# A change to a kernel

A Trainium2 kernel in raw Bass. Each change is traced through the code before it is run; then its result is given, and at the end why.

## The inputs

From the reference program:

~~~python
D_MODEL = 1024
BATCH = 1
SEQ = 512
DEPTH = 1
RWKV_HEADS = 8
RWKV_HEAD = 64
RWKV_WIDTH = RWKV_HEADS * RWKV_HEAD
DECAY_LORA = 64
AAA_LORA = 64
GATE_LORA = 128
RWKV_COLS = 3 * RWKV_WIDTH + DECAY_LORA + AAA_LORA + GATE_LORA
RWKV_SPLITS = [RWKV_WIDTH, 2 * RWKV_WIDTH, 3 * RWKV_WIDTH,
               3 * RWKV_WIDTH + DECAY_LORA, 3 * RWKV_WIDTH + DECAY_LORA + AAA_LORA]
DECAY_SCALE = 0.606531
LN_X_EPS = 64e-5
ATT_HEADS = 8
ATT_HEAD = 64
ATT_WIDTH = ATT_HEADS * ATT_HEAD
ATT_COLS = 3 * ATT_WIDTH
MOBA_BLOCK = 256
MOBA_TOPK = 3
Q_BLOCK = 128
ROPE_THETA = 10000.0
GATE_COLS = 2 * D_MODEL
IN_COLS = RWKV_COLS + ATT_COLS + GATE_COLS
N_GROUPS = 4
EXPERTS_PER_GROUP = 8
N_EXPERTS = N_GROUPS * EXPERTS_PER_GROUP
EXPERT_TOPK = 2
D_EXPERT = D_MODEL // 2
NORM_EPS = 1e-6
NEG_INF = -1e30
kernel_name = 'hybrid_rwkv7_moba_hmoe'
~~~

The reference program's inputs, by name, type and shape:

~~~text
x: float32 [1, 512, 1024]
c: float32 [1, 1024]
w_ada: float32 [1, 1024, 6144]
b_ada: float32 [1, 6144]
ln1_g: float32 [1, 1024]
ln2_g: float32 [1, 1024]
w_in: float32 [1, 1024, 5376]
mu_shift: float32 [1, 1792]
w0: float32 [1, 512]
w_lora_up: float32 [1, 64, 512]
a0: float32 [1, 512]
a_lora_up: float32 [1, 64, 512]
g_lora_up: float32 [1, 128, 512]
k_k: float32 [1, 512]
k_a: float32 [1, 512]
r_k: float32 [1, 8, 64]
lnx_g: float32 [1, 512]
lnx_b: float32 [1, 512]
q_norm_g: float32 [1, 64]
k_norm_g: float32 [1, 64]
w_br_rwkv: float32 [1, 512, 1024]
w_br_moba: float32 [1, 512, 1024]
w_out: float32 [1, 1024, 1024]
w_rg: float32 [1, 1024, 4]
b_rg: float32 [1, 4]
w_re: float32 [1, 1024, 32]
b_re: float32 [1, 32]
w1: float32 [1, 32, 1024, 512]
w3: float32 [1, 32, 1024, 512]
w2: float32 [1, 32, 512, 1024]
~~~

## The kernel

This version passes the check below. Parts that the changes do not touch are left out, as marked.

~~~python
import numpy as np
import concourse.bass as bass
from concourse import mybir
from contextlib import ExitStack
P = 128
SEQ, D = 512, 1024
TT = SEQ // P
KT = D // P
HD = 64
HEADS = 8
W = HEADS * HD
CT = W // P
RW_COLS, ATT_COLS = 3 * W + 256, 3 * W
CH = 64
# ... lines 15 to 17 left out
NEXP, GROUPS, EPG = 32, 4, 8
DE = D // 2
SLOTS = 64
# ... lines 21 to 42 left out
    half = HD // 2
# ... lines 44 to 60 left out
    return np.ascontiguousarray(np.concatenate([np.asarray(v, np.float32) for v in parts.values()], 1)), at
# ... lines 62 to 64 left out
VEC_COLS = sum(k for _, k in VECS)
def hybrid_layer(nc, A, out):
# ... lines 67 to 70 left out
    with ctx:
        def sem(name):
            return ctx.enter_context(nc.semaphore(name))
        def pool_of(stack):
            return lambda name, shape, dt=f32: stack.enter_context(nc.sbuf_tensor(name, shape, dt))
# ... lines 76 to 78 left out
        NADA = 6
# ... lines 80 to 88 left out
        mod = keep("mod", [P, 8, 512])
        x = keep("x", [P, TT, D])
        banks = [ctx.enter_context(nc.psum_tensor(f"banks{i}", [P, 2, 512], f32)) for i in range(4)]
        bank = [banks[i // 2][:, i % 2, :] for i in range(8)]
# ... lines 93 to 95 left out
        ident = const("ident")
# ... lines 97 to 99 left out
        hT = sb("hT", [P, KT, SEQ])
# ... lines 101 to 103 left out
        qkv = sb("qkv", [P, TT, 3 * W])
# ... lines 105 to 119 left out
        ada_turn = ADA_ORDER.index
        def ada_rows_of(n):
# ... lines 122 to 127 stand in the diff
        lora_g = xs[7]
        decay_end = sb("decay_end", [P, CT, NCH])
# ... lines 130 to 135 left out
        INV, INVT = ([group_part(k, at, 256) for k in range(NG)] for at in (1024, 1280))
        PP, XX, WU, HH = ([group_part(k, at, n) for k in range(NG)] for at, n in ((1536, 256), (1792, 256), (2048, 512), (2560, 256)))
# ... lines 138 to 156 left out
        ada_buf = sb("ada_buf", [P, NADA, 512])
        first.close()
        NSLOT = 3
        w_ring = keep("w_ring", [P, 5, KT * DE])
        picked = keep("picked", [P, 2, D])
        xT = keep("xT", [P, KT, 2 * SLOTS])
# ... lines 163 to 173 left out
        W1_IN = [w_ab[:, :], w_tok[:, 1, :], w_ring[:, 4, :]]
        W3_IN = [w_tok[:, 0, :], w_ring[:, 1, :], w_qkv[:, :]]
        W2_IN = [w_ring[:, 2, :], w_ring[:, 3, :], w_ring[:, 0, :]]
# ... lines 177 to 192 stand in the diff
        spare = rt[:, 996:997]
        steps = rt[:, 772:772 + NEXP * (SEQ // SLOTS - 1)].rearrange("p (n s) -> p n s", s=SEQ // SLOTS - 1)
        pass_tmp = rt[0:1, 756:772]
        values = rt[:, 1024:1024 + 2 * TT * 2 * NEXP].rearrange("p (k t c n) -> p (k t) c n", k=2, t=TT, c=2)
# ... lines 197 to 209 left out
        LAST_PAIR, LAST = NEXP // 2 - 1, NEXP - 1
        s_const, s_x, s_vecs, turned_dve = sem("s_const"), sem("s_x"), sem("s_vecs"), sem("turned_dve")
        s_bias2, ada_used, s_ada2 = sem("s_bias2"), sem("ada_used"), sem("s_ada2")
        ring_in = [sem(f"ring_in{i}") for i in range(NRING + 5)]
        ada_ld = [sem(f"ada_ld{i}") for i in range(NADA // 2)] + ring_in[5:8]
        ada_in, ada_mm, ada_out = sem("ada_in"), sem("ada_mm"), sem("ada_out")
# ... lines 216 to 221 left out
        dve_chain, pool_chain = sem("dve_chain"), sem("pool_chain")
        s_done = sem("s_done")
        br_a, br_v, br_mm = sem("br_a"), sem("br_v"), sem("br_mm")
        mg_mm, mg_sig, mg_v, out_mm, x2_done = sem("mg_mm"), sem("mg_sig"), sem("mg_v"), sem("out_mm"), sem("x2_done")
        s_gqk, ssq_qk, sqrt_qk, rstd_qk, rope_done = sem("s_gqk"), sem("ssq_qk"), sem("sqrt_qk"), sem("rstd_qk"), sem("rope_done")
        qk_mm, qk_a = sem("qk_mm"), sem("qk_a")
        s_mm, max_v, exp_a = sem("s_mm"), sem("max_v"), sem("exp_a")
        gn_done, rsum_v, rs_mm, rs_out = (sem(n) for n in ("gn_done", "rsum_v", "rs_mm", "rs_out"))
        cut_a, cut_v = sem("cut_a"), sem("cut_v")
        pt_mm, pt_a, pv_mm, pv_out = sem("pt_mm"), sem("pt_a"), sem("pv_mm"), sem("pv_out")
        s_ln2, s_route_w, ssq2, var2, h2_v = (sem(n) for n in (
            "s_ln2", "s_route_w", "ssq2", "var2", "h2_v"))
        h2_stored, h2t_mm, h2t_a, logit_mm, picks_v, rank_mm = (sem(n) for n in (
# ... lines 235 to 240 stand in the diff
            "up_mm", "silu_done", "hid_v", "ht_mm", "ht_a", "w2_mm"))
        y_v, rows_cut_a, rows_cut_v, prod_mm, prod_v = sem("y_v"), sem("rows_cut_a"), sem("rows_cut_v"), sem("prod_mm"), sem("prod_v")
        ov_now, ov_ready, ov_in, ov_rows, ov_xt, ov_xe = (sem(n) for n in (
            "ov_now", "ov_ready", "ov_in", "ov_rows", "ov_xt", "ov_xe"))
        ov_mm, ov_half, ov_hid, ov_ht, ov_hte, ov_y, ov_ys, ov_out = (sem(n) for n in (
# ... lines 246 to 248 left out
        past = sem("past")
        s_lora_w, s_act_in = sem("s_lora_w"), sem("s_act_in")
        lora_mm, prep_mm, prep_a = sem("lora_mm"), sem("prep_mm"), sem("prep_a")
        scan_done, eprev_in = sem("scan_done"), sem("eprev_in")
        bonus_in, forms_done = sem("bonus_in"), sem("forms_done")
        turn_mm, turn_a, prep_done = sem("turn_mm"), sem("turn_a"), sem("prep_done")
# ... lines 255 to 269 stand in the diff
                   ZR: zr[:, 0:KT, :].rearrange("p k n -> p (k n)"), QF: qkv[:, :, :].rearrange("p t n -> p (t n)"), MF: mod[:, :, :].rearrange("p a n -> p (a n)")}
# ... lines 271 to 277 stand in the diff
        BUF_OF = {(kind, n): v for kind, n, v in FIRST}
        NTH_OF = {(kind, n): sum(w == v for _, _, w in FIRST[:i]) + 1 for i, (kind, n, v) in enumerate(FIRST)}
        Z_N = [256] + [384] * 4
        MIX_AT = {("z", n): KT * sum(Z_N[:n]) for n in range(5)}
# ... lines 282 to 285 left out
        def first_view(kind, n):
            if kind == "ada":
                return flat_of[BUF_OF[kind, n]].rearrange("p (k n) -> p k n", k=KT)
            return flat_of[BUF_OF[kind, n]][:, 0:KT * mix_n(kind, n)].rearrange("p (k n) -> p k n", k=KT)
        def parts_view(kind, n):
            size, buf = KT * mix_n(kind, n), BUF_OF[kind, n]
            lo = part_of[buf][:, 0:size]
# ... lines 293 to 304 stand in the diff
        def slot_view(i, k=KT):
            return slot_flat(slot_of[i]).rearrange("p (k n) -> p k n", k=k)
# ... lines 307 to 310 left out
        NORM_AT = (1, 3)
        CUT_OF = {c[0]: n for n, c in enumerate(CUT)}
# ... lines 313 to 319 stand in the diff
            return tuple(slot_flat(v, ring_r, tokm_r).rearrange("p (k n) -> p k n", k=KT) for v in (CUT[CUT_OF[i]][1], slot_of[i]))
        h_hi, h_lo = x_r[:, :, :], hT_r[:, :, :]
        m_hi, m_lo = hT_r[:, :, :], zr_r[:, 0:KT, :]
# ... lines 323 to 337 left out
        def _(sp):
            for t in range(TT):
                sp.dma_start(x[:, t, :], A["x"][P * t:P * t + P, :]).then_inc(s_sum[t], 16)
# ... lines 341 to 348 stand in the diff
                    sp.dma_start(first_view(kind, n)[:, 4:KT, :], src[:, 4:KT, :]).then_inc(s_ada2, 16)
                    continue
                sp.dma_start(first_view(kind, n), src).then_inc(ring_in[buf], 16)
                if (kind, n) == ("ada", 3):
                    sp.dma_start(lora_wa[0:64, :], A["w_lora_up"]).then_inc(s_lora_w, 16)
                    sp.dma_start(lora_wa[64:128, :], A["a_lora_up"]).then_inc(s_lora_w, 16)
            sp.wait_ge(att_mm, 12)
            sp.dma_start(lora_g, A["g_lora_up"]).then_inc(s_lora_w, 16)
            def ada_pieces(first, last):
                for q in range(first, last):
# ... lines 359 to 365 stand in the diff
                    sp.wait_ge(items[before][1], items[before][2])
                if i == N_BEFORE_MERGE:
                    sp.wait_ge(gn_mm, 1)
                if i == N_BEFORE_MERGE + 2:
                    sp.wait_ge(gn_done, CT)
                    sp.dma_start(w_route[:, :, 0:GROUPS], A["w_rg"].rearrange("(k p) n -> p k n", p=P)).then_inc(s_route_w, 16)
# ... lines 372 to 379 left out
                if i == N_BEFORE_MERGE + 7:
                    sp.wait_ge(mg_mm, 2 * KT)
                    sp.dma_start(x[:, :, :], A["x"].rearrange("(t p) d -> p t d", p=P)).then_inc(s_x, 16)
                k, n = src.shape[1:]
                dst = slot_view(i)[:, 0:k, 0:n] if n <= 512 else slot_view(i, k)
                sp.dma_start(dst, src).then_inc(ring_in[slot_of[i]], 16)
                if i in (2, 4, 5, 6):
                    at = (2, 4, 5, 6).index(i)
# ... lines 388 to 439 stand in the diff
                    load_w2(e - 1)
            for e in (LAST - 1, LAST):
                sp.wait_ge(w2_mm, e - NSLOT + 1)
                landed = w2_part[e - LAST + 1]
                for q in range(len(landed)):
                    part = slice(4096 // len(landed) * q, 4096 // len(landed) * (q + 1))
# ... lines 446 to 461 left out
        MM_EVENTS = ["ab", "t0", "x"] + LEVELS + ["wu", "gh", "q"]
        V_EVENTS = ["me", "mo", "tt", "n0", "m0", "p1", "p2", "p3", "p4", "p5", "g", "q"]
        A_EVENTS = ["x", "nm1", "nm2", "nm3", "nm4", "m5", "wu", "h"]
        W13_BASE = tuple(2 * len(events) for events in (MM_EVENTS, V_EVENTS, A_EVENTS))
# ... lines 466 to 476 left out
        def _(act):
# ... lines 478 to 490 left out
            act.activation(rstd_rows, bank[7][:, :], ACT.Copy).then_inc(first_act, 1)
            def cut_hi(dst, src):
                act.activation(dst, src, ACT.Copy).then_inc(cut_a, 1)
            def cut_first(kind, n, half):
                if half == 0:
                    land(act, kind, n)
# ... lines 497 to 503 stand in the diff
            def cut_h(k):
                if k % 2:
                    act.wait_ge(turned_dve, KT + (k + 1) // 2)
# ... lines 507 to 509 left out
            for half in range(2):
                act.wait_ge(first_dve, 2 + half + 1)
                for k in range(4 * half, 4 * half + 4):
                    if k % 2 == 0:
                        modulated(k)
# ... lines 515 to 520 stand in the diff
                act.wait_ge(z_mm, j + 1)
                act.activation(zr[:, Z_TILES[j], :], z_bank(j)[:, :], ACT.Copy, scale=mu1[:, Z_TILES[j]:Z_TILES[j] + 1]).then_inc(z_scaled, 1)
            def turn_copy(ct, t):
                act.wait_ge(turn_mm, TT * ct + t + 1)
                act.activation(tokm[:, t, ct, :, :].rearrange("p a b -> p (a b)"), bank[7][:, :], ACT.Copy).then_inc(turn_a, 1)
# ... lines 526 to 565 left out
            for b in range(4):
                ct, kind, n = b - 1, "z" if b < 3 else "att", b + 2 if b < 3 else 0
# ... lines 568 to 622 left out
            for half in range(2):
                for ev in A_EVENTS:
# ... lines 625 to 627 left out
                    for k in range(NG):
# ... lines 629 to 636 left out
                        elif ev == "m5":
                            src, dst = a_[:, 256:512], INVT[k]
                        else:
                            src, dst = a_[:, :], group_part(k, 1024, 512, 8)
# ... lines 641 to 726 left out
            for k in range(KT):
                act.wait_ge(mg_v, KT + k + 1)
                if k == 0:
                    act.wait_ge(mg_mm, 2 * KT)
                cut_hi(m_hi[:, k, :], merged[:, k, :])
# ... lines 732 to 742 stand in the diff
            def norm_root(t):
                half_square(1, t)
                act.wait_ge(var2, t + 1)
                act.activation(ln_stat[:, 12 + t:13 + t], ln_stat[:, 8 + t:9 + t], ACT.Sqrt, scale=1.0 / D, bias=eps2).then_inc(ssq2, 1)
# ... lines 747 to 751 left out
            norm_root(1)
            store_h2(0)
            norm_root(2)
# ... lines 755 to 764 stand in the diff
            turned_h2(3, 0)
            turned_h2(3, 1)
# ... lines 767 to 799 left out
            def seq(ins):
                made[0] += 1
                ins.then_inc(pool_chain, 1)
                pool.wait_ge(pool_chain, made[0])
# ... lines 804 to 875 left out
        def _(dve):
            made = [0]
            def seq(ins):
                made[0] += 1
                ins.then_inc(dve_chain, 1)
                dve.wait_ge(dve_chain, made[0])
# ... lines 882 to 887 stand in the diff
            for g in range(4):
# ... lines 889 to 913 left out
            dve.wait_ge(turned_dve, KT)
            def cut_lo(dst, src, hi_, n):
                dve.wait_ge(cut_a, n)
                dve.tensor_tensor(dst, src, hi_.bitcast(f32), ALU.subtract).then_inc(cut_v, 1)
# ... lines 918 to 924 stand in the diff
                dve.wait_ge(first_dve, 2 + half + 1)
                for k in range(4 * half, 4 * half + 4):
# ... lines 927 to 940 stand in the diff
            dve.tensor_scalar(col["k_a1"], col["k_a"], -1.0, 1.0, ALU.mult, ALU.add).then_inc(first_dve, 1)
            dve.tensor_scalar(mu1, mu, -1.0, 1.0, ALU.mult, ALU.add).then_inc(first_dve, 1)
# ... lines 943 to 988 left out
            for b in range(4):
                ct, kind, n = b - 1, "z" if b < 3 else "att", b + 2 if b < 3 else 0
# ... lines 991 to 1191 left out
            shift2, a2 = (mod[:, i:i + 2, :].rearrange("p a n -> p (a n)") for i in (2, 4))
            dve.wait_ge(s_ln2, 16)
            dve.wait_ge(ada_out, 8)
            seq(dve.scalar_tensor_tensor(a2, a2, 1.0, ln2_bc, ALU.add, ALU.mult))
            dve.wait_ge(s_x, 16)
# ... lines 1197 to 1203 stand in the diff
                    dve.wait_ge(mg_v, 2 * KT)
                seq(dve.tensor_tensor(out_sc[:, j % 4, :], bank[4 + t][:, :], mod[:, n, :], ALU.mult))
                xx = x[:, t, 512 * n:512 * n + 512]
                dve.tensor_tensor(xx, xx, out_sc[:, j % 4, :], ALU.add).then_inc(x2_done, 1)
            def norm2(t):
                dve.wait_ge(ssq2, TT + 2 * t + 1)
                dve.tensor_tensor(ln_stat[:, 8 + t:9 + t], ln_stat[:, t:t + 1], ln_stat[:, 4 + t:5 + t], ALU.add).then_inc(var2, 1)
                dve.wait_ge(ssq2, TT + 2 * t + 2)
# ... lines 1212 to 1223 stand in the diff
            def const4(name, n=NEXP):
                return const(name)[:, 0:n].unsqueeze(1).to_broadcast([P, TT, n])
# ... lines 1226 to 1400 left out
        def _(pe):
# ... lines 1402 to 1411 left out
            def ada_columns(n):
                pe.wait_ge(ada_in, ada_turn(n) + 1)
# ... lines 1414 to 1428 stand in the diff
            mm.then_inc(first_turned, 1)
            pe.wait_ge(first_act, SPREAD_AT)
            for t in range(TT):
                mm = pe.transpose(bank[7][:, t * P:t * P + P], x[:, t, (KT - 1) * P:KT * P], ident)
# ... lines 1433 to 1445 stand in the diff
                return mm
            def z_part(j, ks):
                item = 0 if j < 2 else 1 + (j - 2) // 3
                at = P * (j if j < 2 else (j - 2) % 3)
                for k in ks:
                    if j == 0:
                        pe.wait_ge(cut_v, h_cut_count(k) + 1)
                    mm = three_passes(z_bank(j)[:, :], parts_view("z", item), (h_hi, h_lo), k, slice(at, at + P), slice(0, SEQ))
                return mm
# ... lines 1455 to 1471 left out
            def turn(ct, t):
# ... lines 1473 to 1480 left out
            def att_unit(u):
# ... lines 1482 to 1490 left out
                at = 256 * (u % 2)
                for k in range(KT):
# ... lines 1493 to 1511 stand in the diff
            pe.wait_ge(s_lora_w, 32)
            lora(0)
            for b in range(1, 4):
                pe.wait_ge(cut_v, z_cut_count(b + 1) + 2)
# ... lines 1516 to 1552 left out
            def forms(half, k):
# ... lines 1554 to 1557 left out
                for j in range(2):
                    ct = 2 * (k % 2) + j
                    for f in range(4):
                        for odd, c in ((0, 0), (1, 1), (0, 1), (1, 0)):
                            rows, toks = slice(HD * odd, HD * odd + HD), slice(P * sc + CH * c, P * sc + CH * c + CH)
# ... lines 1563 to 1566 left out
            def solve_step(half, k, ev):
                a_, b_ = bank[2 * k], bank[2 * k + 1]
                sc = 2 * half + k // 2
                for i in range(4):
                    ct, odd = head_of(k, i)
                    hc, at = slice(HD * odd, HD * odd + HD), slice(CH * i, CH * i + CH)
                    for c in range(2):
                        rows = slice(CH * c, CH * c + CH)
# ... lines 1575 to 1594 left out
                    for c in range(2):
                        rows, other = slice(CH * c, CH * c + CH), slice(CH * (1 - c), CH * (1 - c) + CH)
# ... lines 1597 to 1711 left out
            def scores(u):
# ... lines 1713 to 1716 left out
                rows = [slice(HD * odd, HD * odd + HD) for odd in range(2)]
# ... lines 1718 to 1794 left out
            def turn_h2(t):
                for n in range(2):
                    pe.wait_ge(h2_v, 2 * t + n + 1)
                    if t:
                        pe.wait_ge(h2t_a, 2 * t - 1 + n)
                    for k in range(4 * n, 4 * n + 4):
# ... lines 1801 to 1833 stand in the diff
            logits(1)
# ... lines 1835 to 1841 stand in the diff
            pe.matmul(ranks, const("before"), PICKS[:, :, :], start=True, stop=False)
            for s in range(1, TT):
                mm = pe.matmul(bank[1][:, NEXP * s:TT * NEXP], ones, PICKS[:, 0:TT - s, :], start=False, stop=(s == TT - 1))
            mm.then_inc(rank_mm, 1)
# ... lines 1846 to 1852 stand in the diff
                mm.then_inc(slots_mm, 1)
# ... lines 1854 to 1859 left out
            pe.wait_ge(slots_v, 1)
# ... lines 1861 to 1867 stand in the diff
                return mm
            def turn_rows_over():
# ... lines 1870 to 1880 stand in the diff
                for k in range(4):
                    mm = pe.transpose(bank[4][:, SLOTS * k:SLOTS * k + SLOTS], hid[:, k:DE:4], ident[0:SLOTS, 0:SLOTS])
                return mm
            def down(c, ks=range(4)):
                w2 = w2_view(W2_IN[c])
# ... lines 1886 to 1896 left out
            def row_products(e):
                for q in (2 * e - 6, 2 * e - 5):
# ... lines 1899 to 1906 left out
                    onto = pair_hot[p % 2][:, P * t:P * t + P]
                    for n in range(2):
                        pe.matmul(product_banks(q)[:, n, :], onto, rows_hi[:, 512 * n:512 * n + 512], start=True, stop=False)
                        mm = pe.matmul(product_banks(q)[:, n, :], onto, rows_lo[:, 512 * n:512 * n + 512], start=False, stop=True)
                    mm.then_inc(prod_mm, 1)
# ... lines 1912 to 1928 stand in the diff
                pe.wait_ge(hid_v, e + 1)
                turn_hid().then_inc(ht_mm, 1)
            def second_product(e):
# ... lines 1932 to 1938 stand in the diff
                for q in range(pieces):
# ... lines 1940 to 1942 left out
                mm.then_inc(w2_mm, 1)
# ... lines 1944 to 1981 left out
            onto = pair_hot[LAST_PAIR % 2].bitcast(f32)
            for n in range(2):
# ... lines 1984 to 1991 stand in the diff
    from concourse import mybir as _mybir
    from concourse.bass_utils import run_bass_kernel_spmd as _run
    nc = _bacc.Bacc("TRN2", target_bir_lowering=False, num_devices=1, dynamic_dma_scratch_size=4096)
    arrays, A = {}, {}
    for name in _INS:
# ... lines 1997 to 1999 left out
        A[name] = nc.dram_tensor(f"in_{name}", a.shape, _mybir.dt.from_np(a.dtype), kind="ExternalInput").ap()
    arrays["in_vecs"] = _np.ascontiguousarray(_np.concatenate(
        [_np.asarray(inputs[n]).reshape(-1)[:k * P].reshape(k, P).T for n, k in VECS], axis=1))
    A["vecs"] = nc.dram_tensor("in_vecs", (P, VEC_COLS), _mybir.dt.float32, kind="ExternalInput").ap()
    w_in = _np.asarray(inputs["w_in"])[0]
# ... lines 2005 to 2012 stand in the diff
    out = nc.dram_tensor("out", (SEQ, D), _mybir.dt.float32, kind="ExternalOutput").ap()
    hybrid_layer(nc, A, out)
    r = _run(nc, [arrays], core_ids=[0])
    return r.results[0]["out"].reshape(1, SEQ, D)
~~~

## The check

Each version is built for the chip and then run in the instruction-level simulator with its race detector on. The run must end, and the outputs must be finite and agree with the reference within bounds. A version can fail by a data race, a semaphore race, a deadlock, NaN or inf, wrong values, a read of memory that it has not written, or a refusal by the build. The simulator fills memory that was never written with NaN and refuses most reads of bytes that still belong to an earlier tile.

## Change 1, to the kernel above

~~~diff
--- before.py
+++ after.py
@@ -122,6 +122,7 @@
             t, i = ((2, 2), (2, 3), (3, 2), (3, 1))[ada_turn(n)]
             return tokm[:, t, i, :, :].rearrange("p a b -> p (a b)")
         row_heads = small[:, 56:57]
+        warm = hT[:, 0, 0:P]
         xp = [ring[:, 2, i, :] for i in range(8)]
         xs = [mod[:, i, :] for i in range(8)]
         lora_wa = tokm[:, 3, 3, :, :].rearrange("p a b -> p (a b)")
@@ -177,16 +178,22 @@
         w13_view = lambda flat: flat.rearrange("p (k n) -> p k n", k=KT)
         w2_view = lambda flat: flat.rearrange("p (k n) -> p k n", k=4)
         h2 = W3_IN[2].rearrange("p (t n) -> p t n", t=TT)
-        h2T = (ada_buf[:, 0:4, :], picked[:, :, :].rearrange("p b (a n) -> p (b a) n", n=SEQ))
+        first_w1 = (ada_buf[:, :, :].rearrange("p k n -> p (k n)"), mod[:, 4:6, :].rearrange("p k n -> p (k n)"))
         ys = mod[0:SLOTS, 2:6, :].rearrange("p (b a) n -> p b (a n)", b=2)
         rt_at = CONST_AT["causal2"][0]
         rt = consts[:, rt_at:rt_at + 1920]
         rt2 = mod[:, 0:2, :].rearrange("p a n -> p (a n)")
         NR = GROUPS + NEXP
+        xT_flat = xT[:, :, :].rearrange("p k n -> p (k n)")
+        h2T_low = picked[:, :, :].rearrange("p b (a n) -> p (b a) n", n=SEQ)
+        h2T_high = [ap.rearrange("p (k n) -> p k n", k=4) for ap in (
+            xT_flat[:, 0:512], xT_flat[:, 512:1024], rt[:, 1024:1536], qkv.rearrange("p t n -> p (t n)")[:, 4096:4608])]
+        h2T = lambda t, k: h2T_low[:, k, P * t:P * t + P] if k < 4 else h2T_high[t][:, k - 4, :]
         w_route, b_route = rt[:, 0:KT * NR].rearrange("p (k n) -> p k n", n=NR), rt[:, 288:288 + NR]
         L = rt[:, 324:324 + TT * NR].rearrange("p (t n) -> p t n", n=NR)
         stats = [rt[:, 468 + 4 * i:472 + 4 * i] for i in range(20)]
         ln_stat = rt[:, 548:564]
+        square_sc = rt[:, 1408:1920]
         gsel, gtmp = (rt[:, 564 + 16 * i:580 + 16 * i].rearrange("p (t n) -> p t n", n=GROUPS) for i in range(2))
         counts, over, over_to, over_from = (rt[:, 596 + 32 * i:628 + 32 * i] for i in range(4))
         ones32 = rt[:, 724:756]
@@ -235,6 +242,8 @@
             "h2_stored", "h2t_mm", "h2t_a", "logit_mm", "picks_v", "rank_mm"))
         exp_in, exp_out, fresh_v, slots_v, slots_mm, gather_v = (sem(n) for n in (
             "exp_in", "exp_out", "fresh_v", "slots_v", "slots_mm", "gather_v"))
+        s_first_w1 = sem("s_first_w1")
+        out_count = lambda j: j + 1 + (1 if j >= TT + 2 else 0)
         w1_in, w3_in, w2_in = ([sem(f"{n}_in{c}") for c in range(NSLOT)] for n in ("w1", "w3", "w2"))
         rows_in, xt_mm, xt_a = [sem(f"rows_in{b}") for b in range(2)], sem("xt_mm"), sem("xt_a")
         up_mm, silu_done, hid_v, ht_mm, ht_a, w2_mm = (sem(n) for n in (
@@ -255,15 +264,15 @@
         solve_mm, solve_v, solve_a = ([sem(f"{n}{k}") for k in range(NG)] for n in ("solve_mm", "solve_v", "solve_a"))
         w13_in = (solve_mm, solve_v, solve_a)
         w2_part = ((w1_in[0], w1_in[2]), (w1_in[1], w3_in[0], w3_in[1], w3_in[2]))
-        IN_PARTS = (NSLOT, *range(NEXP - 4, NEXP))
+        IN_PARTS = (*range(NSLOT, NSLOT + 4), *range(NEXP - 4, NEXP))
         whole_before = lambda e: sum(i % NSLOT == e % NSLOT and i not in IN_PARTS for i in range(min(e, NEXP)))
-        parts_before = lambda e: sum(i % NSLOT == e % NSLOT for i in IN_PARTS if i < e)
-        w1_count = lambda e: 16 * whole_before(e) + (48 if e % NSLOT == 2 else 0)
-        w3_count = lambda e: 16 * whole_before(e) + (48 if e % NSLOT == 1 else 0)
+        parts_count = lambda e: sum(16 if i == NSLOT else 32 for i in IN_PARTS if i <= e and i % NSLOT == e % NSLOT)
+        w1_count = lambda e: 16 * whole_before(e) + (16 if e % NSLOT == 2 else 0)
+        w3_count = lambda e: 16 * whole_before(e) + (16 if e % NSLOT else 0)
         W2_PART_BASE = tuple(tuple((w1_count if s is w1_in[c] else w3_count)(NEXP // NSLOT * NSLOT + NSLOT + c) for s in row for c in range(NSLOT) if s in (w1_in[c], w3_in[c])) for row in w2_part)
         chain_mm, chain_v, s_de2, out_y, out_a = sem("chain_mm"), sem("chain_v"), sem("s_de2"), sem("out_y"), sem("out_a")
         gn_mm, gn_v, gn_a = sem("gn_mm"), sem("gn_v"), sem("gn_a")
-        w_ada = A["w_ada"].rearrange("(k p) n -> p k n", p=P)
+        w_ada = A["w_ada"].rearrange("b p (k n) -> b p k n", k=KT)
         R0, R1, R2, T0, ZR, QF, MF = 0, 1, 2, 3, 5, 6, 7
         flat_of = {R0: ring[:, 0, :, :].rearrange("p k n -> p (k n)"), R1: ring[:, 1, :, :].rearrange("p k n -> p (k n)"),
                    R2: ring[:, 2, :, :].rearrange("p k n -> p (k n)"), T0: tokm[:, 0:2, :, :, :].rearrange("p t c a b -> p (t c a b)"),
@@ -271,7 +280,7 @@
         part_of = {R0: ring_r[:, 0, :, :].rearrange("p k n -> p (k n)"), R1: ring_r[:, 1, :, :].rearrange("p k n -> p (k n)"),
                    T0: tokm_r[:, 0:2, :, :].rearrange("p t c q n -> p (t c q n)"),
                    QF: mid_r[:, 2 * CT * SEQ:], MF: mod_r[:, :, :].rearrange("p a n -> p (a n)")}
-        FIRST = [("ada", 0, R1), ("ada", 2, T0), ("z", 0, R0), ("ada", 1, ZR), ("z", 1, QF), ("ada", 3, R2), ("z", 2, R1), ("z", 3, R0), ("z", 4, QF),
+        FIRST = [("ada", 0, R1), ("ada", 2, T0), ("z", 0, R0), ("z", 1, QF), ("ada", 1, ZR), ("ada", 3, R2), ("z", 2, R1), ("z", 3, R0), ("z", 4, QF),
                  ("att", 0, R1), ("att", 1, R0), ("att", 2, MF), ("att", 3, R1), ("att", 4, R0), ("att", 5, MF)]
         FREE_FOR = {("z", 1): (first_act, TT), ("z", 2): (ada_mm, 1), ("z", 3): (z_mm, 2), ("z", 4): (z_mm, 5), ("att", 0): (z_mm, 8),
                     ("att", 1): (z_mm, 11), ("att", 3): (att_mm, 2), ("att", 4): (att_mm, 4), ("att", 5): (att_mm, 6)}
@@ -293,12 +302,13 @@
             hi = part_of[buf][:, 4096 - 2048:4096] if kind == "att" else part_of[MF][:, 0:size] if buf == R0 else part_of[T0][:, 0:size] if buf == R1 else part_of[QF][:, 3072:3072 + size]
             return tuple(f.rearrange("p (k n) -> p k n", k=KT) for f in (hi, lo))
         items = []
-        w_gate = A["w_gate"].rearrange("(k p) n -> p k n", p=P)
+        blocks_of = lambda name, k: A[name].rearrange("b p (k n) -> b p k n", k=k)
+        w_gate = blocks_of("w_gate", KT)
         N_BEFORE_MERGE = len(items)
         for b, name in enumerate(("w_br_rwkv", "w_br_moba")):
-            items += [(A[name].rearrange("(k p) n -> p k n", p=P), mg_mm, KT * (b + 1))]
-            items += [(w_gate[:, :, D * b + 512 * j:D * b + 512 * j + 512], mg_mm, KT * b + 4 * (j + 1)) for j in range(2)]
-        items += [(A["w_out"].rearrange("(k p) n -> p k n", p=P)[:, :, 512 * j:512 * j + 512], out_mm, TT * (j + 1)) for j in range(2)]
+            items += [(blocks_of(name, CT)[0], mg_mm, KT * (b + 1))]
+            items += [(w_gate[2 * b + j], mg_mm, KT * b + 4 * (j + 1)) for j in range(2)]
+        items += [(blocks_of("w_out", KT)[j], out_mm, TT * (j + 1)) for j in range(2)]
         slot_of = [2, 4, 3, 0, 4, 1, 4, 0]
         nth_in_slot = [slot_of[:i].count(v) + 1 + sum(w == v for _, _, w in FIRST) for i, v in enumerate(slot_of)]
         last_in_slot = [max([j for j in range(i) if slot_of[j] == v], default=None) for i, v in enumerate(slot_of)]
@@ -313,7 +323,8 @@
         CUT_AFTER = {0: 1, KT - 2: 2, KT + 1: 3, KT + 5: 4}
         Z_CUTS = 2 * 5 + KT + 2 * 6
         z_cut_count = lambda n: 2 * n + (0, 4, KT)[min(n, 2)]
-        h_cut_count = lambda k: 2 + k + (2 if k >= 4 else 0)
+        z_half_count = lambda n, half: ((0, 6), (5, 7))[n][half] if n < 2 else z_cut_count(n) + half
+        h_cut_count = lambda k: k + (4 if k >= 4 else 1)
         att_cut_count = lambda n: z_cut_count(5) + 2 * n
         cut_count = lambda n: Z_CUTS + 2 * n + (KT if n == 5 else 0)
         def cut_views(i):
@@ -341,8 +352,9 @@
             for kind, n, buf in FIRST:
                 if (kind, n) in FREE_FOR:
                     sp.wait_ge(*FREE_FOR[kind, n])
-                src = w_ada[:, :, 512 * n:512 * n + 512]
-                if kind != "ada":
+                if kind == "ada":
+                    src = w_ada[n]
+                else:
                     src = A["w_mix"][:, MIX_AT[kind, n]:MIX_AT[kind, n] + KT * mix_n(kind, n)].rearrange("p (k n) -> p k n", k=KT)
                 if (kind, n) == ("ada", 2):
                     sp.dma_start(first_view(kind, n)[:, 0:4, :], src[:, 0:4, :]).then_inc(ring_in[buf], 16)
@@ -359,7 +371,7 @@
                     if q >= NADA:
                         sp.wait_ge(ada_used, q - NADA + 1)
                     n, k = 4 + q // KT, q % KT
-                    sp.dma_start(ada_buf[:, q % NADA, :], w_ada[:, k, 512 * n:512 * n + 512]).then_inc(ada_ld[q % NADA], 16)
+                    sp.dma_start(ada_buf[:, q % NADA, :], w_ada[n, :, k, :]).then_inc(ada_ld[q % NADA], 16)
             for i, (src, _, _) in enumerate(items):
                 before = last_in_slot[i]
                 if before is not None:
@@ -388,52 +400,47 @@
                     ada_pieces(ADA_Q[at - 1] if at else 0, ADA_Q[at])
             w1_src, w3_src = (A[n].rearrange("e (p k) n -> e p (k n)", k=KT) for n in ("w1", "w3"))
             w2_src = A["w2"].rearrange("e (p k) n -> e p (k n)", k=4)
-            def load_quarters(dst, src, landed):
-                for q in range(4):
-                    sp.dma_start(dst[:, 1024 * q:1024 * q + 1024], src[:, 1024 * q:1024 * q + 1024]).then_inc(landed, 16)
+            def load_half(dst, src, half, landed):
+                part = slice(2048 * half, 2048 * half + 2048)
+                sp.dma_start(dst[:, part], src[:, part]).then_inc(landed, 16)
             def load_w13_parts(e):
                 c = e % NSLOT
                 for q in range(4):
                     part = slice(1024 * q, 1024 * q + 1024)
                     sp.wait_ge(up_mm, 4 * (e - NSLOT) + q + 1)
-                    sp.dma_start(W1_IN[c][:, part], w1_src[e][:, part]).then_inc(w13_in[c][q], 16)
+                    if e > NSLOT:
+                        sp.dma_start(W1_IN[c][:, part], w1_src[e][:, part]).then_inc(w13_in[c][q], 16)
                     sp.dma_start(W3_IN[c][:, part], w3_src[e][:, part]).then_inc(w13_in[c][q], 16)
             def load_w13(e):
                 c = e % NSLOT
                 if e in IN_PARTS:
                     return load_w13_parts(e)
-                if e >= NSLOT:
-                    sp.wait_ge(up_mm, 4 * (e - NSLOT + 1))
-                if e == 2:
-                    load_quarters(W1_IN[c], w1_src[e], w1_in[c])
-                else:
-                    sp.dma_start(W1_IN[c], w1_src[e]).then_inc(w1_in[c], 16)
-                if e == 1:
-                    sp.wait_ge(out_mm, 2 * TT)
-                elif e == 2:
-                    load_w2(2)
-                    for b in range(2):
-                        sp.wait_ge(rows_in[b], 16)
-                    sp.wait_ge(h2t_mm, KT)
-                if e == 1:
-                    load_quarters(W3_IN[c], w3_src[e], w3_in[c])
-                else:
-                    sp.dma_start(W3_IN[c], w3_src[e]).then_inc(w3_in[c], 16)
+                sp.wait_ge(up_mm, 4 * (e - NSLOT + 1))
+                sp.dma_start(W1_IN[c], w1_src[e]).then_inc(w1_in[c], 16)
+                sp.dma_start(W3_IN[c], w3_src[e]).then_inc(w3_in[c], 16)
             def load_w2(e):
                 c = e % NSLOT
-                if e == 0:
-                    sp.wait_ge(out_mm, TT)
-                elif e >= NSLOT:
-                    sp.wait_ge(w2_mm, e - NSLOT + 1)
-                if e in (1, 2):
-                    load_quarters(W2_IN[c], w2_src[e], w2_in[c])
-                else:
-                    sp.dma_start(W2_IN[c], w2_src[e]).then_inc(w2_in[c], 16)
-            load_w13(0)
-            load_w2(0)
-            load_w13(1)
-            load_w2(1)
-            load_w13(2)
+                sp.wait_ge(w2_mm, e - NSLOT + 1)
+                sp.dma_start(W2_IN[c], w2_src[e]).then_inc(w2_in[c], 16)
+            sp.wait_ge(ada_used, 8 * KT)
+            sp.dma_start(first_w1[0], w1_src[0][:, 0:3072]).then_inc(s_first_w1, 16)
+            sp.dma_start(W3_IN[0], w3_src[0]).then_inc(w3_in[0], 16)
+            sp.dma_start(W1_IN[0], w1_src[NSLOT]).then_inc(w1_in[0], 16)
+            sp.wait_ge(out_mm, TT)
+            sp.dma_start(W1_IN[1], w1_src[1]).then_inc(w1_in[1], 16)
+            sp.dma_start(W2_IN[0], w2_src[0]).then_inc(w2_in[0], 16)
+            for half, done in enumerate((TT + 3, 2 * TT + 1)):
+                sp.wait_ge(out_mm, done)
+                load_half(W3_IN[1], w3_src[1], half, w3_in[1])
+                load_half(W1_IN[2], w1_src[2], half, w1_in[2])
+                load_half(W2_IN[1], w2_src[1], half, w2_in[1])
+                load_half(W2_IN[2], w2_src[2], half, w2_in[2])
+            sp.wait_ge(h2_v, 2 * TT)
+            sp.dma_start(first_w1[1], w1_src[0][:, 3072:4096]).then_inc(s_first_w1, 16)
+            sp.wait_ge(h2t_mm, KT)
+            sp.wait_ge(rows_in[0], 16)
+            for half in range(2):
+                load_half(W3_IN[2], w3_src[2], half, w3_in[2])
             for e in range(NSLOT, NEXP):
                 load_w13(e)
                 if NSLOT < e < LAST:
@@ -497,7 +504,6 @@
                 ks = slice(4 * half, 4 * half + 4)
                 cut_hi(parts_view(kind, n)[0][:, ks, :], first_view(kind, n)[:, ks, :])
             cut_first("z", 0, 0)
-            cut_first("z", 0, 1)
             act.wait_ge(turned_dve, KT)
             def modulated(k):
                 act.activation(hT[:, k, :], hT[:, k, :], ACT.Identity, scale=scale1[:, k:k + 1], bias=shift1[:, k:k + 1]).then_inc(first_act, 1)
@@ -515,6 +521,7 @@
                     cut_h(k)
                 if half == 0:
                     cut_first("z", 1, 0)
+                    cut_first("z", 0, 1)
                     cut_first("z", 1, 1)
             act.dma_start(consts[:, P:], A["consts"][:, P:]).then_inc(s_const, 16)
             def scaled(j):
@@ -732,11 +739,15 @@
             cut_item(5)
             def half_square(n, t):
                 act.wait_ge(x2_done, TT * n + t + 1)
-                act.activation(h2[:, t, 512 * n:512 * n + 512], x[:, t, 512 * n:512 * n + 512], ACT.Square,
+                if n or t:
+                    act.wait_ge(ssq2, TT + 2 * t if n else t)
+                act.activation(square_sc, x[:, t, 512 * n:512 * n + 512], ACT.Square,
                                accum_out=ln_stat[:, 4 * n + t:4 * n + t + 1]).then_inc(ssq2, 1)
             def turned_h2(t, n):
                 act.wait_ge(h2t_mm, 2 * t + n + 1)
-                act.activation(h2T[n][:, :, P * t:P * t + P], bank[2 + n][:, :].rearrange("p (k n) -> p k n", k=4), ACT.Copy).then_inc(h2t_a, 1)
+                if (t, n) == (2, 1):
+                    act.wait_ge(ssq2, 3 * TT)
+                act.activation(h2T_high[t] if n else h2T_low[:, :, P * t:P * t + P], bank[2 + n][:, :].rearrange("p (k n) -> p k n", k=4), ACT.Copy).then_inc(h2t_a, 1)
             def store_h2(t):
                 act.wait_ge(h2_v, 2 * t + 2)
                 act.dma_start(h2_table[P * t:P * t + P, :], h2[:, t, :]).then_inc(h2_stored, 16)
@@ -755,10 +766,10 @@
             store_h2(1)
             turned_h2(0, 0)
             turned_h2(0, 1)
+            norm_root(3)
+            turned_h2(1, 0)
+            turned_h2(1, 1)
             store_h2(2)
-            turned_h2(1, 0)
-            norm_root(3)
-            turned_h2(1, 1)
             turned_h2(2, 0)
             turned_h2(2, 1)
             store_h2(3)
@@ -882,6 +893,7 @@
             dve.memset(eps_x, LN_X_EPS)
             dve.memset(eps2, NORM_EPS)
             dve.memset(one, 1.0)
+            dve.memset(warm, 1.0)
             dve.memset(row_heads, 0.0).then_inc(dve_chain, 1)
             made[0] += 1
             dve.wait_ge(dve_chain, made[0])
@@ -918,7 +930,7 @@
             def cut_first(kind, n, half):
                 hi_, lo_ = parts_view(kind, n)
                 ks = slice(4 * half, 4 * half + 4)
-                cut_lo(lo_[:, ks, :], first_view(kind, n)[:, ks, :], hi_[:, ks, :], (z_cut_count(n) if kind == "z" else att_cut_count(n)) + half + 1)
+                cut_lo(lo_[:, ks, :], first_view(kind, n)[:, ks, :], hi_[:, ks, :], (z_half_count(n, half) if kind == "z" else att_cut_count(n) + half) + 1)
             def cut_h(k):
                 cut_lo(h_lo[:, k, :], hT[:, k, :], h_hi[:, k, :], h_cut_count(k) + 1)
             def modulated_half(half):
@@ -927,14 +939,15 @@
                     if k % 2 == 0:
                         dve.tensor_scalar(hT[:, k + 1, :], hT[:, k + 1, :], scale1[:, k + 1:k + 2], shift1[:, k + 1:k + 2],
                                           ALU.mult, ALU.add).then_inc(turned_dve, 1)
+                    if k == 0:
+                        cut_first("z", 0, 0)
                     cut_h(k)
-            cut_first("z", 0, 0)
             mod1_half(0)
-            cut_first("z", 0, 1)
             modulated_half(0)
             cut_first("z", 1, 0)
+            cut_first("z", 0, 1)
+            cut_first("z", 1, 1)
             ada_copy(1)
-            cut_first("z", 1, 1)
             ada_copy(3)
             mod1_half(1)
             modulated_half(1)
@@ -1197,7 +1210,7 @@
             out_sc = qkv.rearrange("p t n -> p (t n)")[:, 4096:6144].rearrange("p (i n) -> p i n", i=4)
             def residual(j):
                 n, t = j // TT, j % TT
-                dve.wait_ge(out_mm, j + 1)
+                dve.wait_ge(out_mm, out_count(j))
                 if j >= 4:
                     dve.wait_ge(x2_done, j - 3)
                 elif j == 0:
@@ -1212,12 +1225,17 @@
                 seq(dve.reciprocal(ln_stat[:, 12 + t:13 + t], ln_stat[:, 12 + t:13 + t]))
                 for n in range(2):
                     c = slice(512 * n, 512 * n + 512)
-                    seq(dve.scalar_tensor_tensor(h2[:, t, c], x[:, t, c], ln_stat[:, 12 + t:13 + t], a2[:, c], ALU.mult, ALU.mult))
-                    dve.tensor_tensor(h2[:, t, c], h2[:, t, c], shift2[:, c], ALU.add).then_inc(h2_v, 1)
+                    dve.scalar_tensor_tensor(h2[:, t, c], h2[:, t, c], ln_stat[:, 12 + t:13 + t], shift2[:, c], ALU.mult, ALU.add).then_inc(h2_v, 1)
+            def gained(n, t):
+                c = slice(512 * n, 512 * n + 512)
+                dve.wait_ge(x2_done, TT * n + t + 1)
+                seq(dve.tensor_tensor(h2[:, t, c], x[:, t, c], a2[:, c], ALU.mult))
             for t in range(TT):
                 residual(t)
+                gained(0, t)
             for t in range(TT):
                 residual(TT + t)
+                gained(1, t)
                 norm2(t)
             def of_token(i):
                 return stats[i].unsqueeze(2).to_broadcast([P, TT, NEXP])
@@ -1414,15 +1432,18 @@
                 for i in range(4):
                     mm = pe.matmul(bank[0][:, 4 * n + i:4 * n + i + 1], ada_rows_of(n)[:, P * i:P * i + P], row_heads, start=True, stop=True)
                 mm.then_inc(ada_mm, 1)
-            def keep_running(n):
+            def keep_running(n, onto=bank[7], of=ident):
                 for _ in range(n):
-                    pe.matmul(bank[7][:, 0:P], ident, ident, start=True, stop=True)
+                    pe.matmul(onto[:, 0:P], of, of, start=True, stop=True)
+            pe.wait_ge(dve_chain, 1)
+            keep_running(11, of=warm)
             pe.wait_ge(s_vecs, 32)
             for t in range(TT):
                 pe.wait_ge(s_sum[t], 16)
                 for k in range(KT - 1):
                     mm = pe.transpose(bank[turn_bank[k]][:, t * P:t * P + P], x[:, t, k * P:k * P + P], ident)
             mm.then_inc(first_turned, 1)
+            keep_running(4)
             pe.wait_ge(first_dve, 2)
             for t in range(TT):
                 mm = pe.matmul(bank[7][:, t * P:t * P + P], small[:, 24 + t:25 + t].to_broadcast([P, P]), ident, start=True, stop=True)
@@ -1433,13 +1454,14 @@
             mm.then_inc(first_turned, 1)
             pe.wait_ge(turned_dve, 1)
             ada_products(0)
-            pe.wait_ge(turned_dve, 2)
+            pe.wait_ge(turned_dve, 3)
+            keep_running(5, bank[2])
             ada_columns(0)
             pe.wait_ge(turned_dve, KT)
             ada_products(2)
-            keep_running(4)
+            keep_running(3)
             ada_columns(2)
-            keep_running(6)
+            keep_running(12)
             def three_passes(dst, a, b, k, col_a, col_b, nk=KT):
                 for n, (i, l) in enumerate(((0, 0), (0, 1), (1, 0))):
                     mm = pe.matmul(dst, a[i][:, k, col_a], b[l][:, k, col_b], start=(k == 0 and n == 0), stop=(k == nk - 1 and n == 2))
@@ -1493,19 +1515,21 @@
                     mm = three_passes(bank[4 + g % 3][:, at:at + 256], (h_hi, h_lo), w, k, slice(P * t, P * t + P), slice(0, 256))
                 if u % 2:
                     mm.then_inc(att_mm, 1)
-            pe.wait_ge(cut_v, z_cut_count(0) + 2)
-            z_part(0, range(0, 4))
-            z_part(1, range(0, 4))
+            pe.wait_ge(cut_v, z_half_count(0, 0) + 1)
+            for k in range(4):
+                z_part(0, range(k, k + 1))
+                z_part(1, range(k, k + 1))
+            pe.wait_ge(cut_v, z_half_count(1, 0) + 1)
+            z_part(2, range(0, 4))
             ada_products(1)
-            pe.wait_ge(cut_v, z_cut_count(1) + 1)
-            z_part(2, range(0, 4))
+            z_part(3, range(0, 2))
             pe.wait_ge(first_dve, 3)
             ada_columns(1)
             ada_products(3)
-            z_part(3, range(0, 4))
+            z_part(3, range(2, 4))
             ada_columns(3)
             z_part(4, range(0, 4))
-            pe.wait_ge(cut_v, z_cut_count(1) + 2)
+            pe.wait_ge(cut_v, z_half_count(1, 1) + 1)
             for j in range(5):
                 z_part(j, range(4, KT)).then_inc(z_mm, 1)
             pe.wait_ge(s_act_in, 1)
@@ -1801,33 +1825,38 @@
                         mm = pe.transpose(bank[2 + n][:, P * (k % 4):P * (k % 4) + P], h2[:, t, k * P:k * P + P], ident)
                     mm.then_inc(h2t_mm, 1)
             thrice = bank[0][:, 0:3 * TT * NR].rearrange("p (t c n) -> p t c n", t=TT, c=3)
-            def run_dense(n):
+            def run_dense(n, onto=bank[5]):
                 for _ in range(n):
-                    pe.matmul(bank[5][:, :].rearrange("p (a n) -> p a n", a=4), ident, ident.unsqueeze(1).to_broadcast([P, 4, P]), start=True, stop=True)
+                    pe.matmul(onto.rearrange("p (a n) -> p a n", a=4), ident, ident.unsqueeze(1).to_broadcast([P, 4, P]), start=True, stop=True)
             def logits(t):
                 for k in range(KT):
                     if k % 4 == 0:
                         pe.wait_ge(h2t_a, 2 * t + k // 4 + 1)
-                    mm = pe.matmul(thrice[:, t, :, :], h2T[k // 4][:, k % 4, P * t:P * t + P], w_route[:, k, :].unsqueeze(1).to_broadcast([P, 3, NR]),
+                    mm = pe.matmul(thrice[:, t, :, :], h2T(t, k), w_route[:, k, :].unsqueeze(1).to_broadcast([P, 3, NR]),
                                    start=(k == 0), stop=(k == KT - 1))
                 return mm
-            for j in range(2 * TT):
-                i = len(items) - 2 + j // TT
-                if j == TT:
-                    pe.wait_ge(cut_v, cut_count(5) + 2)
-                if j >= TT:
-                    pe.wait_ge(x2_done, j - TT + 1)
-                else:
-                    pe.wait_ge(ada_out, 5 + j)
-                for k in range(KT):
-                    if j == 0:
+            def out_part(n, t, ks):
+                for k in ks:
+                    if n == 0 and t == 0:
                         pe.wait_ge(cut_v, cut_count(4) + 2 + k + 1)
-                    mm = three_passes(bank[4 + j % TT][:, :], (m_hi, m_lo), cut_views(i), k,
-                                      slice(P * (j % TT), P * (j % TT) + P), slice(0, 512))
-                mm.then_inc(out_mm, 1)
-                if j == 2 * TT - 2:
-                    turn_h2(0)
+                    mm = three_passes(bank[4 + t][:, :], (m_hi, m_lo), cut_views(len(items) - 2 + n), k, slice(P * t, P * t + P), slice(0, 512))
+                return mm
+            for t in range(TT):
+                pe.wait_ge(ada_out, 5 + t)
+                out_part(0, t, range(KT)).then_inc(out_mm, 1)
+            pe.wait_ge(cut_v, cut_count(5) + 2)
+            for t in range(2):
+                pe.wait_ge(x2_done, t + 1)
+                out_part(1, t, range(KT)).then_inc(out_mm, 1)
+            for t in range(2, TT):
+                pe.wait_ge(x2_done, t + 1)
+                mm = out_part(1, t, range(0, KT // 2))
+            mm.then_inc(out_mm, 1)
+            for t in range(2, TT):
+                out_part(1, t, range(KT // 2, KT)).then_inc(out_mm, 1)
             pe.wait_ge(s_route_w, 64)
+            turn_h2(0)
+            run_dense(2, bank[1])
             turn_h2(1)
             logits(0)
             turn_h2(2)
@@ -1835,7 +1864,7 @@
             turn_h2(3)
             logits(2)
             logits(3).then_inc(logit_mm, 1)
-            run_dense(7)
+            run_dense(5)
             pe.wait_ge(fresh_v, 1)
             pe.wait_ge(picks_v, 2)
             ranks = bank[1][:, 0:TT * NEXP]
@@ -1846,7 +1875,7 @@
             for t in range(TT):
                 mm = pe.matmul(bank[7][:, 0:NEXP], ones, PICKS[:, t, :], start=(t == 0), stop=(t == TT - 1))
             mm.then_inc(rank_mm, 1)
-            run_dense(2)
+            run_dense(1)
             def fill_table(dst, of):
                 for j in range(2 * TT):
                     mm = pe.matmul(dst, slot_hot[:, j, :], of[:, j, :], start=(j == 0), stop=(j == 2 * TT - 1))
@@ -1861,7 +1890,7 @@
             fill_pairs(bank[4], 0)
             pe.wait_ge(slots_v, 2)
             fill_pairs(bank[6], 1)
-            run_dense(5)
+            run_dense(4)
             def turn_rows(b):
                 for k in range(KT):
                     mm = pe.transpose(turned(k // 4)[:, k % 4, :], picked[:, b, k:D:KT], ident)
@@ -1870,11 +1899,12 @@
                 for k in range(KT):
                     mm = pe.transpose(turned_over[:, k, :], picked[0:SLOTS, 0, k:D:KT], ident[0:SLOTS, 0:SLOTS])
                 return mm
-            def up(c, b, ks=range(KT)):
+            def up(c, b, ks=range(KT), w1_of=None):
                 w1, w3 = w13_view(W1_IN[c]), w13_view(W3_IN[c])
+                w1_of = w1_of or (lambda k: w1[:, k, :])
                 for k in ks:
                     rows = xT[:, k, SLOTS * b:SLOTS * b + SLOTS]
-                    pe.matmul(bank[2][0:SLOTS, :], rows, w1[:, k, :], start=(k == 0), stop=(k == KT - 1))
+                    pe.matmul(bank[2][0:SLOTS, :], rows, w1_of(k), start=(k == 0), stop=(k == KT - 1))
                     mm = pe.matmul(bank[3][SLOTS:P, :], rows, w3[:, k, :], start=(k == 0), stop=(k == KT - 1))
                 return mm
             def turn_hid():
@@ -1912,17 +1942,21 @@
             def first_products(e):
                 c = e % NSLOT
                 pe.wait_ge(xt_a, 2 * (e // 2) + (2 if e else 1))
+                if e == 0:
+                    pe.wait_ge(s_first_w1, 32)
+                elif e not in IN_PARTS or e == NSLOT:
+                    pe.wait_ge(w1_in[c], w1_count(e) + (16 if e > NSLOT or c else 0))
                 if e not in IN_PARTS:
-                    pe.wait_ge(w1_in[c], w1_count(e) + 16)
                     pe.wait_ge(w3_in[c], w3_count(e) + 16)
                 if e:
                     pe.wait_ge(hid_v, e)
                 for q in range(4):
                     if e in IN_PARTS:
-                        pe.wait_ge(w13_in[c][q], W13_BASE[c] + 32 * (parts_before(e) + 1))
+                        pe.wait_ge(w13_in[c][q], W13_BASE[c] + parts_count(e))
                     if e == 0 and q == 2:
                         pe.wait_ge(xt_a, 2)
-                    up(c, e % 2, range(2 * q, 2 * q + 2)).then_inc(up_mm, 1)
+                    w1_of = (lambda k: first_w1[k // 6][:, 512 * (k % 6):512 * (k % 6) + 512]) if e == 0 else None
+                    up(c, e % 2, range(2 * q, 2 * q + 2), w1_of).then_inc(up_mm, 1)
                     if e == LAST and q in (0, 2):
                         row_products(LAST + q // 2)
             def hidden_turned(e):
@@ -1932,7 +1966,7 @@
                 c, turn = e % NSLOT, 16 * (e // NSLOT + 1)
                 pe.wait_ge(ht_a, e + 1)
                 if e < LAST - 1:
-                    pe.wait_ge(w2_in[c], turn + (48 if c else 0))
+                    pe.wait_ge(w2_in[c], turn + (16 if c else 0))
                 if e:
                     pe.wait_ge(y_v, 2 * e)
                 pieces = len(w2_part[e - LAST + 1]) if e >= LAST - 1 else 1
@@ -1984,8 +2018,7 @@
                 pe.wait_ge(y_v, 2 * NEXP - 1 + n)
                 for t in range(TT):
                     pe.matmul(bank[TT * n + t][:, :], onto[:, P * t:P * t + P], pair_rows[:, 512 * n:512 * n + 512], start=True, stop=True).then_inc(last_mm, 1)
-_INS = ["x", "w_ada", "b_ada", "ln2_g", "w_lora_up", "a_lora_up", "g_lora_up", "q_norm_g", "k_norm_g", "w_br_rwkv", "w_br_moba",
-        "w_out", "w_rg", "b_rg", "w_re", "b_re", "w1", "w3", "w2"]
+_INS = ["x", "b_ada", "ln2_g", "w_lora_up", "a_lora_up", "g_lora_up", "q_norm_g", "k_norm_g", "w_rg", "b_rg", "w_re", "b_re", "w1", "w3", "w2"]
 def kernel(**inputs):
     import numpy as _np
     import concourse.bacc as _bacc
@@ -2005,8 +2038,11 @@
     blocks = [w_in[:, 3 * W:RW_COLS]] + [_np.concatenate([w_in[:, W * a + P * ct:W * a + P * ct + P] for a in (1, 0, 2)], 1) for ct in range(CT)]
     blocks += [w_in[:, RW_COLS + 256 * h:RW_COLS + 256 * h + 256] for h in range(6)]
     arrays["in_w_mix"] = _np.ascontiguousarray(_np.concatenate([b.reshape(KT, P, -1).transpose(1, 0, 2).reshape(P, -1) for b in blocks], 1))
-    arrays["in_w_gate"] = _np.ascontiguousarray(w_in[:, RW_COLS + ATT_COLS:])
-    for name in ("w_mix", "w_gate"):
+    by_block = lambda w, n: _np.ascontiguousarray(w.reshape(-1, P, w.shape[1] // n, n).transpose(2, 1, 0, 3).reshape(w.shape[1] // n, P, -1))
+    arrays["in_w_gate"] = by_block(w_in[:, RW_COLS + ATT_COLS:], 512)
+    for name, n in (("w_ada", 512), ("w_out", 512), ("w_br_rwkv", D), ("w_br_moba", D)):
+        arrays[f"in_{name}"] = by_block(_np.asarray(inputs[name])[0], n)
+    for name in ("w_mix", "w_gate", "w_ada", "w_out", "w_br_rwkv", "w_br_moba"):
         A[name] = nc.dram_tensor(f"in_{name}", arrays[f"in_{name}"].shape, _mybir.dt.float32, kind="ExternalInput").ap()
     arrays["in_consts"] = CONSTS
     A["consts"] = nc.dram_tensor("in_consts", CONSTS.shape, _mybir.dt.float32, kind="ExternalInput").ap()
~~~

### Trace

1. The diff in order:
 - `warm` over `hT[:, 0, 0:P]`.
 - `first_w1` over `ada_buf` plus `mod[:, 4:6]`; h2T spread over `picked`, `xT`, `rt[:, 1024:1536]`, `qkv` 4096:4608; `square_sc` at `rt[:, 1408:1920]`.
 - New `s_first_w1`, `out_count`; `IN_PARTS` and the weight counts.
 - `FIRST` swaps z1 and ada1; weights laid out in blocks.
 - `z_half_count`, `h_cut_count`.
 - SP expert loads rewritten, in halves.
 - ACT cut order, squares, turns.
 - DVE `warm` memset, cut order, `gained`, new norm2.
 - PE filler matmuls, z order, split out product, `up` with `w1_of`, new waits.
 - Host blocks.

2. Does filler read unwritten `hT`? `dve.memset(warm, 1.0)` precedes the `row_heads` memset, which increments `dve_chain`; PE waits `dve_chain` 1. The Trainium skill gives VectorE a strict FIFO, so `warm` is written first. Overwriting `hT` follows transposes that PE issues after the filler, and matmuls complete in program order. `keep_running(5, bank[2])` comes with the wait raised from `turned_dve` 2 to 3; the `turn_bank` order is left out, so the exact drain is not visible.

3. Do the cut counts agree? ACT order: z0 half 0 (1), h k=0..3 (2..5), z1 half 0 (6), z0 half 1 (7), z1 half 1 (8), h k=4..7 (9..12). `z_half_count` + 1 gives 1, 7, 6, 8; `h_cut_count(k)` + 1 gives 2..5 and, for k=4..7, 9..12. z2 starts at `z_cut_count(2)` = 12. DVE follows the same order: z0 half 0 at k=0 before `cut_h(0)`, then 2..5, z1 half 0, z0 half 1, z1 half 1, h 4..7. `cut_v` therefore has the same numbering.

4. PE: waits 1, then `z_part(0, k)` waits `cut_v` k+2, and `z_part(1, k)` follows it. `z_part(2)` waits 6, which is z1 half 0. The second halves wait 8, covering z0 half 1 at 7; h k=4..7 is waited by j=0. Is there a cycle with `ada_copy(1)`? It sits after all z1 cuts on DVE, and these need only ACT. PE reaches `ada_products(1)` after `cut_v` 6. No cycle. The banks of `ada_products` and `z_bank` are left out; the printed lines show no conflict from moving z3's first two k.

5. `FIRST`: z1 waits `first_act` TT, raised by early ACT work that needs neither z1 nor ada1. Per-buffer ordinals are unchanged, since QF and ZR are different buffers.

6. Expert counts. `IN_PARTS` = 3,4,5,6,28..31.
 - e=0: `s_first_w1` 32 from two DMAs; w3 16.
 - e=1: w1 16; w3 0+16+16 = 32, two halves.
 - e=2: w1 0+16+16 = 32; w3 32, both halves.
 - e=3: w1_in[0] wait is 16 × one whole = 16, the early load of `w1_src[NSLOT]`; each `w13_in[0][q]` gets one DMA, `parts_count` 16.
 - e=6: 48 = 16 + 32, matched by two further DMAs. e=4: 32. e=31: 32+32+32 = 96.
 - e=7: w1 16+16 = 32, w3 16+16+16 = 48; increments 16+16 and 32+16.
 - e=9: w1 32, from e=3 and e=9.
 - W2 base, c=0: whole multiples of 3 less 3, 6, 30 is 8, so 128; w1_in[0] got one early plus seven (9..27) = 128. c=2: 144 = 32 + 7 × 16.
 - w2: e=1 32, e=4 48, matching two halves and then a whole load.

7. Are halves loaded over live out weights? `out_mm` is 4 after n=0; tiles 0 and 1 make 5 and 6; k 0..3 of tiles 2 and 3 give one increment, 7; tiles 2 and 3 end at 8 and 9. SP waits TT+3 = 7 for columns 0:2048, exactly k 0..3 at 512 each, and 9 for the rest. At 7 all four tiles have finished k 0..3. DVE `out_count`: j=4 5, j=5 6, j=6 8, j=7 9. All correct.

8. Is the load to `mod[:, 4:6]` over live a2? a2 is read only in `gained`, each completed through `seq`; the load waits `h2_v` 8. `ys[:, 1]` overlays it later, in the overflow loop, after PE has finished e=0's up products. Indexing: k=0..5 in `ada_buf` (3072 columns), k=6,7 at offsets 0 and 512 of the second piece. `ada_buf` itself is free at `ada_used` 64, all pieces; h2T no longer lies there.

9. Is W3_IN[2], which carries `h2`, overwritten early now that only `rows_in[0]` is awaited? PE's reads are closed by `h2t_mm` 8. The gather's start is left out, but rows from the whole table need all four stores, so one gather finishing covers them as well as two did.

10. h2 arithmetic: `gained` forms x·a2, then norm2 multiplies by rstd and adds shift2, the same value. `gained` completes through `seq` before norm2's in-place step. The square no longer writes `h2`, so ACT and DVE do not collide there. DVE reading `x` beside ACT's read is harmless.

11. `square_sc` reuse: n=0 waits `ssq2` t; n=1 waits 4+2t, after squares and sqrt roots so far. norm2's waits 5+2t and 6+2t are unchanged. `turned_h2(2, 1)` writes `rt[:, 1024:1536]`, overlapping at 1408:1536; it waits `ssq2` 12, the total of 8 squares and 4 roots, and `norm_root(3)` precedes it on ACT. Later `values` writes need picks and so come after logits. Who else owns `rt` 1536:1920 then is left out; x2_done orders the first square behind attention and merge.

12. `xT` as h2T_high[0] and [1]: written after `h2t_mm`, so after every out product on PE; row turning writes it after logits. `qkv` 4096:4608 is `out_sc` slot 0, last read in residual(4), before the `h2_v` 8 behind `turn_h2(3)`. Each view is [P,4,128], matching the bank view. ACT turning order keeps `h2t_a` at 1..8, which `turn_h2` and `logits` expect.

13. Is there a deadlock at the tail? ACT's `norm_root(3)` before `turned_h2(1, 0)` needs `x2_done` 8, hence `out_mm` 9, which PE issues before any `turn_h2`. `run_dense(2, bank[1])` writes a merge bank already drained, since the out product waited on cuts of all merged chunks.

14. Host: `by_block` yields (blocks, P, k·n). w_ada gives 12 blocks, `w_gate[2*b+j]` matches the old columns D·b+512·j, and branch weights give one block of 4×1024. Names removed from `_INS` are all declared in the loop.

15. No count fails and no cycle appears. The riskiest new access is the half load over the out weights, closed by `sp.wait_ge(out_mm, done)` with 7 and 9; next is `rt[:, 1024:1536]`, closed by the `ssq2` wait at 12. Left-out bank maps and `rt` owners leave some doubt. The forecast is a pass.

Verdict before the run: it passes the check (chance of passing: 77 in 100).

### Result

The version passed the check. It also gave the right result on a Trainium2 chip.

## Why change 1 passed

A near version failed with a data race:

~~~text
PsumBankConflict: PSUM bank conflict (core 0): PE WRITE(banks2) and the earlier DVE READ(banks2) both use PSUM bank 5, partitions 0-31, and nothing orders them: the earlier instruction is DVE instruction #475 and engine PE is only synchronized with DVE instructions through #474.
Prior Instruction I-2941 : DVE TensorTensor wait:S[x2_done]>=2 out=[dt.float32@qkv_set+4608:[[6144, 128], [1, 512]]] in=[dt.float32@banks2_set+512:[[1024, 128], [1, 512]], dt.float32@mod_set+512:[[4096, 128], [1, 512]]] op=AluOpType.mult  update:S[dve_chain]++1
[cut]
~~~

From that version to this one:

~~~diff
--- before.py
+++ after.py
@@ -1826,7 +1826,7 @@
                     mm.then_inc(h2t_mm, 1)
             thrice = bank[0][:, 0:3 * TT * NR].rearrange("p (t c n) -> p t c n", t=TT, c=3)
-            def run_dense(n):
+            def run_dense(n, onto=bank[5]):
                 for _ in range(n):
-                    pe.matmul(bank[5][:, :].rearrange("p (a n) -> p a n", a=4), ident, ident.unsqueeze(1).to_broadcast([P, 4, P]), start=True, stop=True)
+                    pe.matmul(onto.rearrange("p (a n) -> p a n", a=4), ident, ident.unsqueeze(1).to_broadcast([P, 4, P]), start=True, stop=True)
             def logits(t):
                 for k in range(KT):
@@ -1857,5 +1857,5 @@
             pe.wait_ge(s_route_w, 64)
             turn_h2(0)
-            run_dense(2)
+            run_dense(2, bank[1])
             turn_h2(1)
             logits(0)
~~~

The easiest place to break is the filler between `turn_h2(0)` and `turn_h2(1)`. There PE has waited on DVE no further than `h2_v` 2, which follows `norm2(0)`. DVE next runs `residual(5)`, which reads `bank[4 + t]` with t=1, bank 5.

The near version's `run_dense(2)` wrote `bank[5]` there. Its message names that pair: the read, I-2941, waits `x2_done` 2 (j-3 for j=5), takes `banks2_set+512` (bank 5) and writes `qkv_set+4608` (slot 1 of `out_sc`). PE was synchronized through #474; the read is #475.

`run_dense(2, bank[1])` moves the write away from banks 5 to 7, which residuals 5 to 7 still read. `turn_h2` uses banks 2 and 3, `logits` bank 0, and the later `ranks` matmuls in bank 1 follow on PE. Bank 1's earlier readers are left out; the pass shows no conflict there.

`run_dense(5)` may keep `bank[5]`: `turn_h2(3)` has waited `h2_v` 8, behind `norm2(3)` and every residual.

The rule is in the message and in the Trainium skill's PSUM page: engines must be ordered by bank and quadrant, whatever the filler's value. No chip run of the near version is shown.

The trace in hindsight. Step 13 decided it: it named `run_dense(2, bank[1])`, but closed it with "a merge bank already drained". Which banks the merge used is left out, so that was a guess. It never set the filler against `residual(5)`, which is still to read bank 5 at that point, nor checked `run_dense(5)`, which still writes bank 5.

No step that bears on the result is false. Step 8's "read only in `gained`" is loose: the line that forms a2 also reads it in place, but earlier on DVE than every `gained`, so the conclusion stands. The counts in steps 3, 6, 7 and 11 recompute as stated. Steps 2 and 4 (bank maps), 9 (gather start) and 11 (`rt` owners) rested on left-out lines; the pass reports no failure at any of them.

To carry over. When filler matmuls are added between PE steps, take the last semaphore value PE has waited for from each other engine and list which PSUM banks and quadrants that engine still has to read or write after it without first waiting for a PE instruction behind the filler; the filler needs a bank or quadrant outside that list which holds no result still needed, or must be ordered after those accesses, for example by a wait for them before it.
